# A change to a kernel

A Trainium2 kernel in raw Bass. Each change is traced through the code before it is run; then its result is given, and at the end why.

## The inputs

From the reference program:

~~~python
D_MODEL = 1024
BATCH = 1
SEQ = 512
DEPTH = 2
CHUNK = 64
N_MIXERS = 4
GROUP_WIDTH = D_MODEL // N_MIXERS
MIX_WIDTH = N_MIXERS * GROUP_WIDTH
GM_HEADS = 4
GM_HEAD_DIM = GROUP_WIDTH // GM_HEADS
GM_BLOCK = 128
MLA_HEADS = 4
MLA_NOPE_DIM = 64
MLA_ROPE_DIM = 32
MLA_QK_DIM = MLA_NOPE_DIM + MLA_ROPE_DIM
MLA_V_DIM = GROUP_WIDTH // MLA_HEADS
MLA_Q_RANK = 192
MLA_KV_RANK = 128
ROPE_THETA = 10000.0
ATTN_BLOCK = 128
S5_GROUP = 16
S5_GROUPS = GROUP_WIDTH // S5_GROUP
S5_STATE = 64
S5_DT_MIN = 1e-3
S5_DT_MAX = 1e-1
HG_HEADS = 4
HG_DK = GROUP_WIDTH // HG_HEADS
HG_DV = GROUP_WIDTH // HG_HEADS
D_FF = 2816
CONV_W = 3
DN_ALPHA = (2 * DEPTH) ** 0.25
DN_BETA = (8 * DEPTH) ** -0.25
ADA_SCALE = 0.25
IN_SIZES = (GROUP_WIDTH, GROUP_WIDTH, MLA_Q_RANK, MLA_KV_RANK, MLA_ROPE_DIM,
            GROUP_WIDTH, GROUP_WIDTH, GROUP_WIDTH, GROUP_WIDTH, GROUP_WIDTH)
IN_COLS = sum(IN_SIZES)
IN_SPLITS = tuple(sum(IN_SIZES[:i + 1]) for i in range(len(IN_SIZES) - 1))
~~~

The reference program's inputs, by name, type and shape:

~~~text
x: float32 [1, 512, 1024]
c: float32 [1, 1024]
ln_in_g: float32 [1024]
ln_in_b: float32 [1024]
hg_lb_logits: float32 [2, 256]
w_ada: float32 [2, 1024, 6144]
b_ada: float32 [2, 6144]
w_in: float32 [2, 1024, 2144]
gm_ln_g: float32 [2, 256]
gm_ln_b: float32 [2, 256]
gm_ws: float32 [2, 4, 128, 128]
gm_bs: float32 [2, 4, 128]
mla_q_norm: float32 [2, 192]
mla_kv_norm: float32 [2, 128]
mla_w_uq: float32 [2, 192, 384]
mla_w_ukv: float32 [2, 128, 512]
s5_a_re: float32 [2, 16, 64]
s5_a_im: float32 [2, 16, 64]
s5_b_re: float32 [2, 16, 64, 16]
s5_b_im: float32 [2, 16, 64, 16]
s5_c_re: float32 [2, 16, 16, 64]
s5_c_im: float32 [2, 16, 16, 64]
s5_d: float32 [2, 256]
s5_log_step: float32 [2, 16]
s5_w_glu: float32 [2, 256, 256]
s5_b_glu: float32 [2, 256]
hg_norm_g: float32 [2, 256]
merge_g: float32 [2, 1024]
w_out: float32 [2, 1024, 1024]
ln1_g: float32 [2, 1024]
ln1_b: float32 [2, 1024]
w_up: float32 [2, 1024, 5632]
conv_w: float32 [2, 3, 5632]
conv_b: float32 [2, 5632]
w_down: float32 [2, 2816, 1024]
ln2_g: float32 [2, 1024]
ln2_b: float32 [2, 1024]
~~~

## The kernel

This version passes the check below. Parts that the changes do not touch are left out, as marked.

~~~python
from contextlib import ExitStack
# ... lines 2 to 7 stand in the diff
AX_X = mybir.AxisListType.X
P = 128
D = 1024
T = 512
L = 2
KD = D // P
NB = T // P
CHUNK = 64
NCH = T // CHUNK
# ... lines 17 to 25 left out
ST = 8
# ... lines 27 to 63 stand in the diff
      ("s5_cre", ST * 16), ("s5_cim", ST * 16), ("s5_sre", ST), ("s5_sim", ST), ("s5_sls", ST),
      ("s5_d", CT), ("w_glu", CT * GW), ("b_glu", CT), ("hg_lb", CT * L), ("hg_sel", CT * L), ("hg_g", CT),
# ... lines 66 to 72 stand in the diff
        at[name] = (o, n)
        o += n
    return at, o
# ... lines 76 to 96 stand in the diff
        g2p = sb("g2p", [P, KD])
# ... lines 98 to 104 stand in the diff
            a = taken[0] if at is None else at
            if at is None:
                taken[0] += n
            assert a + n <= SCRATCH, a + n
            return scr[:, a:a + n]
        def tiles(ap, n, w=T):
            return ap.rearrange("p (n w) -> p n w", w=w)
# ... lines 112 to 131 left out
        s50 = taken[0]
# ... lines 133 to 140 left out
        qe = tiles(carve(CT * T, s50 + 3 * CT * T), CT)
        pp = tiles(carve(2 * T, s50 + 8 * T), 2)
# ... lines 143 to 160 stand in the diff
                   "s5_y", "s5_gelu", "s5_glu", "s5_gate", "s5_done"),
            **sems("hg_f", "hg_lnf", "hg_b", "hg_arg", "hg_exp", "hg_ke", "hg_ktr", "hg_ktok", "hg_u", "hg_s", "hg_zero",
                   "hg_larg", "hg_lexp", "hg_lqk", "hg_lmm", "hg_lcp", "hg_omm", "hg_osq", "hg_done"),
            **sems("r_sq", "r_stat", "r_var", "r_sd", "r_diag", "r_bcast", "r_used"),
            **sems("q_mm", "q_out", "k_mm", "k_out", "v_mm", "v_out", "sc_mm", "sc_max", "sc_exp", "sc_norm", "pt_mm", "pt_out",
# ... lines 166 to 171 stand in the diff
            return pa[:, o + a:o + (w if n is None else a + n)]
# ... lines 173 to 175 left out
        def c_f(name, a=0, n=None):
            o, w = CF_AT[name]
            return cf[:, o + a:o + (w if n is None else a + n)]
        ident = c_f("ident")
        ones = c_f("ones")
# ... lines 181 to 187 left out
        def wait_apart(eng, s, value):
            eng.wait_ge(s, value)
            carry[eng]()
        class Chain:
            def __init__(self, eng, s, per_layer):
                self.eng, self.s, self.per, self.l, self.n, self.base = eng, s, per_layer, 0, 0, 0
            def post(self, ins):
                self.n += 1
                ins.then_inc(self.s, 1)
                return ins
            def settle(self):
                self.eng.wait_ge(self.s, self.l * self.per + (self.base + self.n))
# ... lines 200 to 206 left out
            def close(self, ins):
                assert self.per > self.n, self.n
# ... lines 209 to 240 stand in the diff
            sp.wait_ge(S["out_done"], 16)
        @block.tensor
        def _(pe):
            mm = nc.tensor.matmul
            carry[pe] = lambda: mm(banks[7][:, 63:64], ones, ones[:, 0:1], start=True, stop=True)
# ... lines 246 to 252 stand in the diff
                    for k in range(nk):
# ... lines 254 to 285 stand in the diff
                        pe.wait_ge(S["proj_out"], l * NPROJ + U1 + 1)
                    else:
                        pe.wait_ge(S["s5_pin"], l * ST + t)
# ... lines 289 to 301 left out
                for j in range(NPROJ):
# ... lines 303 to 323 left out
                    else:
                        for k in range(KD):
                            last = mm(bank[:, :], w[:, k, :], hm[:, k, :], start=(k == 0), stop=(k == KD - 1))
# ... lines 327 to 337 stand in the diff
                        s5_c(j - 6)
                pe.wait_ge(S["s5_gelu"], l * CT + CT)
                pe.wait_ge(S["proj_out"], l * NPROJ + NPROJ)
# ... lines 341 to 407 left out
                row_stats(qe[:, 0:1, :], 1, P, 76, ones[:, 0:1]).then_inc(S["r_stat"], 1)
                pe.wait_ge(S["r_diag"], l * 7 + 3)
                for r in range(2):
                    last = mm(banks[2 + r][:, :], ones, dg[:, r, :], start=True, stop=True)
                last.then_inc(S["r_bcast"], 1)
                pe.wait_ge(S["r_used"], l * 2 + 1)
                wq = p_a("w_uq").rearrange("p (k h m) -> p k h m", k=2, m=QK)
                ws = p_a("w_uqs").rearrange("p (k h m) -> p k h m", k=2, m=ROPE)
                for h in range(HEADS):
                    if h == 0:
# ... lines 418 to 486 left out
                for g in range(4):
                    last = row_stats(hm[:, 2 * g:2 * g + 2, :], 2, P, 96 + NB * g, ones[:, 0:1])
                last.then_inc(S["r_stat"], 1)
# ... lines 490 to 535 stand in the diff
            carry[v] = lambda: V.memset(idle_col(), 0.0)
            ch = Chain(v, S["dve_chain"], 1024)
            def norm(n):
                v.wait_ge(S["ln_stat"], n)
                mean, sq, var, rstd, mr = (st[:, 4 * i:4 * i + 4] for i in range(5))
                ch.post(V.tensor_scalar(mean, banks[7][:, 64:68], 1.0 / D, None, ALU.mult))
                ch.link(V.tensor_scalar(sq, banks[7][:, 68:72], 1.0 / D, 1e-5, ALU.mult, ALU.add))
                ch.link(V.tensor_tensor(var, mean, mean, ALU.mult))
                ch.link(V.tensor_tensor(var, sq, var, ALU.subtract))
                V.tensor_scalar(var, var, 1e-5, None, ALU.max).then_inc(S["ln_var"], 1)
                v.wait_ge(S["ln_sd"], n)
                ch.link(V.reciprocal(rstd, var))
                ch.link(V.tensor_tensor(mr, mean, rstd, ALU.mult))
                for b in range(NB):
                    ch.post(V.tensor_scalar(dg[:, 0, b * P:(b + 1) * P], ident, rstd[:, b:b + 1], None, ALU.mult))
                for b in range(NB):
                    ins = V.tensor_scalar(dg[:, 1, b * P:(b + 1) * P], ident, mr[:, b:b + 1], None, ALU.mult)
                ins.then_inc(S["ln_diag"], 1)
                v.wait_ge(S["ln_bcast"], n)
                for k in range(KD):
                    ch.post(V.tensor_tensor(xa[:, k, :], xa[:, k, :], banks[0][:, :], ALU.mult))
# ... lines 557 to 562 stand in the diff
                    .then_inc(S["r_var"], 1)
                v.wait_ge(S["r_sd"], n_sd)
                ch.link(V.reciprocal(st[:, dst:dst + width], st[:, dst:dst + width]))
            def diagonals(r, cols, last_inc):
                for b in range(NB):
                    ins = V.tensor_scalar(dg[:, r, b * P:(b + 1) * P], ident, st[:, cols[b]:cols[b] + 1], None, ALU.mult)
                if last_inc:
                    ins.then_inc(S["r_diag"], 1)
# ... lines 571 to 577 stand in the diff
            V.memset(small[:, 91:92], 0.0).then_inc(S["layer_done"], 1)
            with v.Fori(0, L) as l:
                ch.layer(l)
                v.wait_ge(S["ln_x"], (2 * l + 1) * KD)
                v.wait_ge(S["para_in"], 16 * l + 16)
                W = lambda i: sp_[:, i * P:(i + 1) * P]
# ... lines 584 to 628 left out
                        ch.post(V.tensor_scalar(bd[:, r, :, 64 * g:64 * g + 64], src, c_f("pair", g, 1), None, ALU.mult))
                for r, nm in ((0, "s5_cre"), (1, "s5_cim")):
                    src = p_a(nm).rearrange("p (s n) -> p s n", n=16)
# ... lines 632 to 640 left out
                for j in range(L):
                    ins = V.tensor_tensor(small[:, 46 + 2 * j:48 + 2 * j], lg[:, :, j], small[:, 44:46], ALU.subtract)
                ins.then_inc(S["s5_par"], 1)
# ... lines 644 to 646 left out
                ch.link(V.tensor_tensor(small[:, 52:54], small[:, 48:50], small[:, 50:52], ALU.mult))
# ... lines 648 to 655 stand in the diff
                    v.wait_ge(S["s5_b"], l * ST + t + 1)
                    v.wait_ge(S["s5_tab"], l * ST + t + 1)
                    if t:
                        v.wait_ge(S["s5_bp"], l * ST + t)
# ... lines 660 to 677 left out
                def s5_skip(c):
# ... lines 679 to 694 stand in the diff
                                ALU.mult).then_inc(S["ln_par"], 1)
                v.wait_ge(S["proj_out"], l * NPROJ + F1 + 1)
# ... lines 697 to 702 left out
                for c in range(CT):
                    ins = V.tensor_scalar(bc[:, c, :], bc[:, c, :], 2.0 ** -63, None, ALU.max)
# ... lines 705 to 863 left out
                for c in range(CT):
                    for b in range(NB):
                        cols = slice(b * P, (b + 1) * P)
# ... lines 867 to 869 left out
                for c in range(CT):
                    ins = V.tensor_tensor(ym[:, c, :], ym[:, c, :], kc[:, c, :], ALU.mult)
                    ins.then_inc(S["gm_done"], 1)
                rows_rstd(l * 3 + 3, l * 3 + 3, 96, 16, 1.0 / GW, 1e-6, 24)
                for g in range(4):
                    if g >= 2:
                        v.wait_ge(S["r_bcast"], l * 9 + 5 + g - 1)
                    diagonals(g % 2, [24 + 4 * g + b for b in range(NB)], True)
# ... lines 878 to 899 stand in the diff
                        m = i * 4 + r
                        v.wait_ge(S["up_tap"], l * (2 * KF) + i * 4 + r + 1)
                        dst, bank = cv[:, r, :], banks[2 + r]
                        V.scalar_tensor_tensor(dst[:, 1:T], bank[:, 0:T - 1], pb[:, bass.ds(m * 3 + (o + 1), 1)],
                                               dst[:, 1:T], ALU.mult, ALU.add).then_inc(S["up_mid"], 1)
                        v.wait_ge(S["up_mid"], l * (2 * KF) + i * 4 + (r + 1))
                        V.scalar_tensor_tensor(dst[:, 2:T], bank[:, 0:T - 2], pb[:, bass.ds(m * 3 + o, 1)],
                                               dst[:, 2:T], ALU.mult, ALU.add).then_inc(S["up_conv"], 1)
                        if r % 2:
# ... lines 909 to 917 stand in the diff
                ch.close(V.memset(idle_col(), 0.0))
        @block.scalar
        def _(a):
# ... lines 921 to 931 stand in the diff
                for k in range(KD):
                    a.wait_ge(S["ln_normed"], (n - 1) * KD + (k + 1))
# ... lines 934 to 942 stand in the diff
                a.wait_ge(S["para_in"], 16 * l + 16)
                A(W(0), p_a("s5_ls"), ACT.Exp)
                A(small[:, 24:32], p_a("s5_sls"), ACT.Exp).then_inc(S["s5_ang"], 1)
# ... lines 946 to 1046 left out
                a.wait_ge(S["gm_done"], l * CT + CT)
                A(hm[:, 0, :], ym[:, 0, :], ACT.Square)
# ... lines 1049 to 1056 stand in the diff
                        m = i * 4 + r
                        a.wait_ge(S["up_h"], l * KF + i * 2 + (r // 2 + 1))
                        wait_apart(a, S["up_mm"], l * (2 * KF) + i * 4 + r + 1)
                        A(cv[:, r, :], banks[2 + r][:, :], ACT.Identity, scale=pb[:, bass.ds(m * 3 + (o + 2), 1)],
                          bias=pb[:, bass.ds(m + ob, 1)]).then_inc(S["up_tap"], 1)
# ... lines 1062 to 1068 stand in the diff
            G = nc.gpsimd
            carry[g] = lambda: G.tensor_tensor(idle_col(), c_f("half_pi"), c_f("half_pi"), ALU.add)
            g.wait_ge(S["const_in"], 16)
# ... lines 1072 to 1079 left out
            with g.Fori(0, L) as l:
# ... lines 1081 to 1102 left out
                for t in range(ST + 1):
                    if t < ST:
                        add_in(t)
                    if t:
# ... lines 1107 to 1113 stand in the diff
    import concourse.bacc as _bacc
    from concourse.bass_utils import run_bass_kernel_spmd as _run
    a = {k: np.asarray(v) for k, v in inputs.items()}
    def cols(v):
        return np.swapaxes(v.reshape(*v.shape[:-1], -1, P), -1, -2)
    def chunks(w, nk=KD):
        n = w.shape[2] // P
        return w.reshape(L, nk, P, n, P).transpose(0, 3, 2, 1, 4)
# ... lines 1122 to 1125 left out
    krs = np.concatenate([kr[:, :, ROPE // 2:], kr[:, :, :ROPE // 2]], 2)
# ... lines 1127 to 1133 stand in the diff
        return out
# ... lines 1135 to 1167 left out
    pack = lambda names: np.concatenate([par[n].reshape(L, P, w) for n, w in names], 2)
# ... lines 1169 to 1176 left out
    const = {
        "rope_c": rc, "rope_s": rs, "iota": np.tile(t, (P, 1)), "reset": np.tile(t % CHUNK != 0, (P, 1)),
        "ident": np.eye(P), "ones": np.ones((P, P)), "head": head, "nhead": 0.0 - head,
        "pair": np.stack([(p // 16) % 2 == g for g in range(2)], 1), "half_pi": np.full((P, 1), 1.5707963),
        "mask_q": np.tile(p < CHUNK, (P, 1)), "mask_k": np.tile(np.where(p >= CHUNK, NEG, 0.0), (P, 1)),
    }
    s_, t_ = p[:, None], p[None, :]
# ... lines 1184 to 1195 stand in the diff
    for n, v in arrays.items():
# ... lines 1197 to 1200 left out
        args.append(nc.dram_tensor(f"in_{n}", v.shape, mybir.dt.from_np(v.dtype), kind="ExternalInput").ap())
    args.append(nc.dram_tensor("out_0", (P, KD, T), F32, kind="ExternalOutput").ap())
# ... lines 1203 to 1206 left out
~~~

## The check

Each version is built for the chip and then run in the instruction-level simulator with its race detector on. The run must end, and the outputs must be finite and agree with the reference within bounds. A version can fail by a data race, a semaphore race, a deadlock, NaN or inf, wrong values, a read of memory that it has not written, or a refusal by the build. The simulator fills memory that was never written with NaN and refuses most reads of bytes that still belong to an earlier tile.

## Change 1, to the kernel above

~~~diff
--- before.py
+++ after.py
@@ -2,6 +2,7 @@
 import concourse.bass as bass
 from concourse import mybir
 F32 = mybir.dt.float32
+F32R = mybir.dt.float32r
 I32 = mybir.dt.int32
 ALU = mybir.AluOpType
 ACT = mybir.ActivationFunctionType
@@ -27,37 +28,38 @@
 DFF = 2816
 KF = DFF // P
 NP2 = KF // 2
-DK = KF // 2
 ALPHA = (2 * L) ** 0.25
 SCALE = float(QK) ** -0.5
 LEVELS = [32, 16, 8, 4, 2, 1]
 NEG = -1.0e30
 MAGIC = 12582912.0
 TWO_PI = 6.283185
-MOD_A, MOD_B, MOD_C = 16, 24, 8
 (U0, U1, F0, F1, Q0, Q1, I0, I1, G0, G1, CKV, CQ0, CQ1, AV0, AV1, AU0, AU1) = range(17)
 NPROJ = 17
-def chunk_order():
-    order = [("ada", j) for j in range(MOD_A)]
-    b = MOD_A
-    for j in range(NPROJ):
-        order.append(("win", j))
-        for _ in range(2 if j < MOD_B - NPROJ else 1):
-            order.append(("ada", b))
-            b += 1
-    order += [("out", m) for m in range(KD)]
-    order += [("ada", b + m) for m in range(MOD_C)]
-    order += [("up", m) for m in range(2 * KF)]
-    order += [("down", m) for m in range(2 * KD)]
-    return order
-ORDER = chunk_order()
+ORDER = [("win", j) for j in range(NPROJ)] + [("out", m) for m in range(KD)] + \
+    [("up", m) for m in range(2 * KF)] + [("down", k) for k in range(KF)]
 POS = {c: n for n, c in enumerate(ORDER)}
 RING = 4
+AHEAD = RING - 1
+SLOT = KD * P
 NCHUNK = len(ORDER)
 NVIRT = -(-NCHUNK // RING) * RING
 SLOT_TOTAL = [len(range(s, NCHUNK, RING)) for s in range(RING)]
-SCRATCH = 26000
-SLOT = DK * P
+FIRST_OUT, FIRST_UP, FIRST_DOWN = POS[("out", 0)], POS[("up", 0)], POS[("down", 0)]
+NSPLIT = NCHUNK - FIRST_OUT
+SCRATCH = 24064
+MOD_L = 48
+MOD_PRE = MOD_BODY = L * MOD_L // (L + 1)
+MOD_EARLY = 8
+ARING = 2
+assert MOD_PRE * (L + 1) == L * MOD_L and MOD_PRE % ARING == 0
+DOWN_DONE = [KD - 1] + list(range(KD - 1))
+def mods_after(j):
+    if j < MOD_EARLY // 2:
+        return range(2 * j, 2 * j + 2)
+    if 6 <= j < 6 + ST:
+        return range(MOD_EARLY + 3 * (j - 6), MOD_EARLY + 3 * (j - 5))
+    return range(0)
 PA = [("b_ada", 48), ("gm_g", GW), ("gm_b", GW), ("gm_ws", HEADS * P), ("gm_bs", CT * P),
       ("q_norm", 2), ("kv_norm", 1), ("w_uq", 2 * HEADS * QK), ("w_uqs", 2 * HEADS * ROPE), ("w_ukv", 2 * GW),
       ("s5_are", CT * 64), ("s5_aim", CT * 64), ("s5_ls", CT * 64), ("s5_bre", CT * 64), ("s5_bim", CT * 64),
@@ -66,7 +68,7 @@
       ("merge", KD), ("ln1_g", KD), ("ln1_b", KD)]
 PB = [("conv_w", 3 * 2 * KF), ("conv_b", 2 * KF), ("ln2_g", KD), ("ln2_b", KD), ("ln2_a", 1)]
 CF = [("rope_c", T), ("rope_s", T), ("iota", T), ("reset", T), ("ident", P), ("ones", P), ("head", 2), ("nhead", 2),
-      ("pair", 2), ("half_pi", 1), ("mask_q", P), ("mask_k", P), ("levels", 7 * P), ("c", KD), ("lng", KD), ("lnb", KD)]
+      ("pair", 2), ("half_pi", 1), ("mask_q", P), ("mask_k", P), ("levels", 7 * P), ("lng", KD), ("lnb", KD)]
 def offsets(pack):
     at, o = {}, 0
     for name, n in pack:
@@ -76,21 +78,27 @@
 PA_AT, PA_N = offsets(PA)
 PB_AT, PB_N = offsets(PB)
 CF_AT, CF_N = offsets(CF)
-def trunk(nc, x, consts, par_a, par_b, w_ada, w_in, w_out, w_up, w_down, out):
+def trunk(nc, x, consts, c_row, par_a, par_b, w_ada, w_in, w_out, w_up, w_down, out):
     ctx = ExitStack()
     with ctx:
         def sb(name, shape, dt=F32):
             return ctx.enter_context(nc.sbuf_tensor(name, shape, dt))
         banks = [ctx.enter_context(nc.psum_tensor(f"bank{i}", [P, T], F32)) for i in range(8)]
+        def twins(name, shape):
+            with nc.sbuf_tensor(name, shape, F32) as plain:
+                pass
+            return plain, sb(name + "_r", shape, F32R)
         xa = sb("xa", [P, KD, T])
-        hm = sb("hm", [P, KD, T])
-        ym = sb("ym", [P, KD, T])
-        ring = sb("ring", [P, RING, SLOT])
+        hm, hm_r = twins("hm", [P, KD, T])
+        ym, ym_r = twins("ym", [P, KD, T])
+        ring, ring_r = twins("ring", [P, RING, SLOT])
+        ada = sb("ada", [P, ARING, D])
+        silu_c = sb("silu_c", [P, D])
+        mods = sb("mods", [P, L * MOD_L])
         pa = sb("pa", [P, PA_N])
         pb = sb("pb", [P, PB_N])
         cf = sb("cf", [P, CF_N])
-        silu_c = sb("silu_c", [P, KD])
-        mod = sb("mod", [P, 48])
+        mod = sb("mod", [P, 40])
         s1c = sb("s1c", [P, KD])
         s2c = sb("s2c", [P, KD])
         g1p = sb("g1p", [P, KD])
@@ -98,7 +106,7 @@
         ga = sb("ga", [P, 2, KD])
         st = sb("st", [P, 64])
         small = sb("small", [P, 96])
-        scr = sb("scr", [P, SCRATCH])
+        scr, scr_r = twins("scr", [P, SCRATCH])
         idle = sb("idle", [P, 128])
         taken = [0]
         def carve(n, at=None):
@@ -143,18 +151,25 @@
         qk2 = tiles(carve(2 * T, s50 + 12 * T), 2)
         bd = carve(2 * CT * P).rearrange("p (r c n) -> p r c n", r=2, n=P)
         cbd = carve(2 * ST * 32).rearrange("p (r s n) -> p r s n", r=2, n=32)
-        sp_ = carve(12 * P)
+        sp_ = carve(12 * P, s50 + 6 * T)
         dg = tiles(carve(2 * T), 2)
+        yh = tiles(scr_r[:, 0:KD * T], KD)
+        wh0 = KF * T
+        wh = tiles(scr_r[:, wh0:wh0 + RING * SLOT], RING, SLOT)
         hf = tiles(carve(KF * T, 0), KF)
-        cv = tiles(carve(6 * T, KF * T), 6)
-        assert (KF + 6) * T <= taken[0] - 2 * T
+        cv0 = wh0 + RING * SLOT
+        cv = tiles(carve(6 * T, cv0), 6)
+        hs0 = cv0 + 6 * T
+        hs = tiles(scr_r[:, hs0:hs0 + 4 * T], 4)
+        assert hs0 + 4 * T <= taken[0] - 2 * T and taken[0] == SCRATCH
         def sems(*names):
             return {n: ctx.enter_context(nc.semaphore(n)) for n in names}
+        ada_in = [ctx.enter_context(nc.semaphore(f"ada_in{i}")) for i in range(ARING)]
         landed = [ctx.enter_context(nc.semaphore(f"landed{i}")) for i in range(RING)]
         S = {
-            **sems("const_in", "para_in", "parb_in", "x_in", "chunk_used", "layer_done", "mixers_done", "out_done"),
+            **sems("const_in", "para_in", "parb_in", "x_in", "chunk_used", "c_in", "layer_done", "mixers_done", "out_done"),
             **sems("dve_chain", "act_chain", "pool_chain"),
-            **sems("silu_ready", "mod_a", "mod_b", "mod_c", "mod_ready", "ln_par", "ln_sq", "ln_stat", "ln_var", "ln_sd",
+            **sems("silu_ready", "ada_used", "mod_ready", "ln_par", "ln_sq", "ln_stat", "ln_var", "ln_sd",
                    "ln_diag", "ln_bcast", "ln_normed", "ln_x", "h_ready", "resid_mm", "resid"),
             **sems("proj_mm", "proj_out"),
             **sems("s5_ang", "s5_trig", "s5_par", "s5_turn", "s5_tab", "s5_b", "s5_pin", "s5_bp", "s5_pout", "s5_h", "s5_c",
@@ -166,6 +181,7 @@
                    "pv_mm", "mla_done"),
             **sems("gm_var", "gm_sd", "gm_vn", "gm_mm", "gm_done"),
             **sems("up_mm", "up_tap", "up_mid", "up_conv", "up_silu", "up_h"),
+            **sems("w_hi", "w_lo", "y_out", "y_hi", "y_lo", "h_hi", "h_lo", "f_hi", "f_lo", "down_mm"),
         }
         def p_a(name, a=0, n=None):
             o, w = PA_AT[name]
@@ -209,32 +225,38 @@
                 ins.then_inc(self.s, self.per - self.n)
         @block.sync
         def _(sp):
+            sp.dma_start(silu_c[:, :], c_row).then_inc(S["c_in"], 16)
             sp.dma_start(cf[:, :], consts).then_inc(S["const_in"], 16)
             sp.dma_start(xa[:, :, :], x).then_inc(S["x_in"], 16)
+            for i in range(MOD_PRE):
+                if i >= ARING:
+                    sp.wait_ge(S["ada_used"], i - ARING + 1)
+                sp.dma_start(ada[:, i % ARING, :], w_ada[0, i]).then_inc(ada_in[i % ARING], 16)
             with sp.Fori(0, L) as l:
                 sp.wait_ge(S["mixers_done"], l + 1)
                 sp.dma_start(pa[:, :], par_a[l]).then_inc(S["para_in"], 16)
                 def load(n):
                     kind, j = ORDER[n]
                     sp.wait_ge(S["chunk_used"], l * NVIRT + (n + 1))
-                    src = {"ada": w_ada, "win": w_in, "out": w_out, "up": w_up, "down": w_down}[kind]
-                    w = SLOT if kind == "down" else KD * P
-                    sp.dma_start(ring[:, n % RING, 0:w], src[l, j]).then_inc(landed[n % RING], 16)
-                first_up = POS[("up", 0)]
-                for n in range(first_up):
+                    src = {"win": w_in, "out": w_out, "up": w_up, "down": w_down}[kind]
+                    sp.dma_start(ring[:, n % RING, :], src[l, j]).then_inc(landed[n % RING], 16)
+                for n in range(FIRST_UP):
                     load(n)
-                    if n == MOD_A + 4:
+                    if n == 4:
                         sp.wait_ge(S["layer_done"], l + 1)
                         sp.dma_start(pb[:, :], par_b[l]).then_inc(S["parb_in"], 16)
-                used0 = sp.snap(l * NVIRT + (first_up + 1))
+                    for i in mods_after(n):
+                        sp.wait_ge(S["ada_used"], l * MOD_BODY + (MOD_PRE + i - ARING + 1))
+                        sp.dma_start(ada[:, i % ARING, :], w_ada[l + 1, i]).then_inc(ada_in[i % ARING], 16)
+                used0 = sp.snap(l * NVIRT + (FIRST_UP + 1))
                 with sp.Fori(0, NP2) as i:
                     used = sp.snap(used0 + i * 4)
                     need = [used] + [sp.snap(used + r) for r in range(1, 4)]
                     for r in range(4):
-                        n = first_up + r
+                        n = FIRST_UP + r
                         sp.wait_ge(S["chunk_used"], need[r])
-                        sp.dma_start(ring[:, n % RING, 0:KD * P], w_up[l, i * 4 + r]).then_inc(landed[n % RING], 16)
-                for n in range(POS[("down", 0)], NCHUNK):
+                        sp.dma_start(ring[:, n % RING, :], w_up[l, i * 4 + r]).then_inc(landed[n % RING], 16)
+                for n in range(FIRST_DOWN, NCHUNK):
                     load(n)
             sp.wait_ge(S["ln_x"], (2 * L + 1) * KD)
             sp.dma_start(out, xa[:, :, :]).then_inc(S["out_done"], 16)
@@ -246,7 +268,13 @@
             def chunk(l, n):
                 need = l * (16 * SLOT_TOTAL[n % RING]) + 16 * (n // RING + 1)
                 pe.wait_ge(landed[n % RING], need)
-                return ring[:, n % RING, 0:SLOT].rearrange("p (k m) -> p k m", m=P)
+                return ring[:, n % RING, :].rearrange("p (k m) -> p k m", m=P)
+            def parts(n):
+                return [a[:, n % RING, :].rearrange("p (k m) -> p k m", m=P) for a in (wh, ring_r)]
+            def thrice(dst, w_hi, w_lo, x_hi, x_lo, start, stop):
+                first = mm(dst, w_hi, x_hi, start=start, stop=False)
+                mm(dst, w_lo, x_hi, start=False, stop=False)
+                return first, mm(dst, w_hi, x_lo, start=False, stop=stop)
             def row_stats(src, nk, rows, col, rhs):
                 w = rhs.shape[-1]
                 for b in range(NB):
@@ -254,32 +282,27 @@
                         last = mm(banks[7][:, col + w * b:col + w * (b + 1)], src[0:rows, k, b * P:(b + 1) * P],
                                   rhs, start=(k == 0), stop=(k == nk - 1))
                 return last
-            def norm(n):
-                pe.wait_ge(S["ln_sq"], n * KD)
-                row_stats(xa, KD, P, 64, ones[:, 0:1])
-                row_stats(hm, KD, P, 68, ones[:, 0:1]).then_inc(S["ln_stat"], 1)
+            def norm_stats(before, n, k):
+                pe.wait_ge(S["ln_sq"], before * KD + (n + 1))
+                for src, col in ((xa, 64), (hm, 68)):
+                    for b in range(NB):
+                        last = mm(banks[7][:, col + b:col + b + 1], src[:, k, b * P:(b + 1) * P], ones[:, 0:1],
+                                  start=(n == 0 and col + b == 64), stop=(n == KD - 1), skip_group_check=True)
+                if n == KD - 1:
+                    last.then_inc(S["ln_stat"], 1)
+            def norm_spread(n):
                 pe.wait_ge(S["ln_diag"], n)
                 for r in range(2):
                     last = mm(banks[r][:, :], ones, dg[:, r, :], start=True, stop=True)
                 last.then_inc(S["ln_bcast"], 1)
-            def mod_cols(l, j0, j1, bank=7):
-                for j in range(j0, j1):
-                    w = chunk(l, POS[("ada", j)])
-                    for k in range(KD):
-                        last = mm(banks[bank][:, j:j + 1], w[:, k, :], silu_c[:, k:k + 1],
-                                  start=(k == 0), stop=(k == KD - 1))
-                        if k == 0:
-                            last.then_inc(S["chunk_used"], 1)
-                return last
             pe.wait_ge(S["const_in"], 16)
             mm(banks[7][:, 63:64], ones, ones[:, 0:1], start=True, stop=True).then_inc(S["chunk_used"], RING - 1)
-            norm(1)
-            pe.wait_ge(S["silu_ready"], 1)
+            for k in range(KD):
+                norm_stats(0, k, k)
+            norm_spread(1)
             with pe.Fori(0, L) as l:
-                mod_cols(l, 0, MOD_A).then_inc(S["mod_a"], 1)
                 for k in range(KD):
                     pe.wait_ge(S["h_ready"], (2 * l) * KD + (k + 1))
-                b_next = MOD_A
                 def s5_b(t):
                     if t == 0:
                         pe.wait_ge(S["s5_par"], 1 + l)
@@ -327,11 +350,6 @@
                             if k == 0:
                                 last.then_inc(S["chunk_used"], 1)
                     last.then_inc(S["proj_mm"], 1)
-                    n_b = 2 if j < MOD_B - NPROJ else 1
-                    last = mod_cols(l, b_next, b_next + n_b)
-                    if j == NPROJ - 1:
-                        last.then_inc(S["mod_b"], 1)
-                    b_next += n_b
                     if 3 <= j < 3 + ST:
                         s5_b(j - 3)
                     if 6 <= j < 6 + ST:
@@ -490,46 +508,62 @@
                 for g in range(4):
                     pe.wait_ge(S["r_diag"], l * 7 + 4 + g)
                     mm(banks[g][:, :], ones, dg[:, g % 2, :], start=True, stop=True).then_inc(S["r_bcast"], 1)
-                pe.wait_ge(S["r_used"], l * 2 + 2)
                 for m in range(KD):
-                    w = chunk(l, POS[("out", m)])
+                    w_hi, w_lo = parts(FIRST_OUT + m)
+                    pe.wait_ge(S["w_lo"], l * NSPLIT + (m + 1))
                     if m >= 4:
                         pe.wait_ge(S["resid"], (2 * l) * KD + m - 3)
                     for k in range(KD):
-                        last = mm(banks[m % 4][:, :], w[:, k, :], ym[:, k, :], start=(k == 0), stop=(k == KD - 1))
+                        if m == 0:
+                            pe.wait_ge(S["y_lo"], l * KD + (k + 1))
+                        first, last = thrice(banks[m % 4][:, :], w_hi[:, k, :], w_lo[:, k, :], yh[:, k, :],
+                                             ym_r[:, k, :], k == 0, k == KD - 1)
                         if k == 0:
-                            last.then_inc(S["chunk_used"], 1)
+                            first.then_inc(S["chunk_used"], 1)
                     last.then_inc(S["resid_mm"], 1)
-                mod_cols(l, MOD_A + MOD_B, 48, bank=6).then_inc(S["mod_c"], 1)
-                norm(2 * l + 2)
-                wait_apart(pe, S["h_ready"], (2 * l + 1) * KD + KD)
-                first_up = POS[("up", 0)]
+                    if m >= 2:
+                        norm_stats(2 * l + 1, m - 2, m - 2)
+                for k in range(KD - 2, KD):
+                    norm_stats(2 * l + 1, k, k)
+                norm_spread(2 * l + 2)
+                wait_apart(pe, S["h_lo"], l * KD + KD)
                 with pe.Fori(0, NP2) as i:
                     for r in range(4):
-                        n = first_up + r
-                        pe.wait_ge(landed[n % RING],
-                                   l * (16 * SLOT_TOTAL[n % RING]) + i * 16 + 16 * (n // RING + 1))
-                        w = ring[:, n % RING, 0:KD * P].rearrange("p (k m) -> p k m", m=P)
-                        pe.wait_ge(S["up_conv"], l * (2 * KF) + i * 4 + r + 1)
+                        w_hi, w_lo = parts(FIRST_UP + r)
+                        pe.wait_ge(S["w_lo"], l * NSPLIT + i * 4 + (FIRST_UP - FIRST_OUT + r + 1))
+                        pe.wait_ge(S["up_conv"], l * (2 * KF) + i * 4 + (r + 1))
                         for k in range(KD):
-                            last = mm(banks[2 + r][:, :], w[:, k, :], hm[:, k, :], start=(k == 0), stop=(k == KD - 1))
+                            first, last = thrice(banks[2 + r][:, :], w_hi[:, k, :], w_lo[:, k, :], ym_r[:, k, :],
+                                                 hm_r[:, k, :], k == 0, k == KD - 1)
                             if k == 0:
-                                last.then_inc(S["chunk_used"], 1)
+                                first.then_inc(S["chunk_used"], 1)
                         last.then_inc(S["up_mm"], 1)
-                pe.wait_ge(S["up_h"], l * KF + KF + 2)
-                for m in range(KD):
-                    for half in range(2):
-                        w = chunk(l, POS[("down", 2 * m + half)])
-                        if half == 0 and m >= 2:
-                            pe.wait_ge(S["resid"], (2 * l + 1) * KD + m - 1)
-                        for k in range(DK):
-                            last = mm(banks[m % 2][:, :], w[:, k, :], hf[:, half * DK + k, :],
-                                      start=(half == 0 and k == 0), stop=(half == 1 and k == DK - 1))
-                            if k == 0:
-                                last.then_inc(S["chunk_used"], 1)
-                    last.then_inc(S["resid_mm"], 1)
+                def down(k, slot, half, f_need, w_need):
+                    pe.wait_ge(S["f_lo"], f_need)
+                    pe.wait_ge(S["w_lo"], w_need)
+                    w_hi, w_lo = parts(slot)
+                    for m in (DOWN_DONE if k == KF - 1 else range(KD)):
+                        first, last = thrice(banks[m][:, :], w_hi[:, m, :], w_lo[:, m, :], hs[:, half, :],
+                                             hs[:, 2 + half, :], k == 0, k == KF - 1)
+                        if m == (KD - 1 if k == KF - 1 else 0):
+                            first.then_inc(S["chunk_used"], 1)
+                        if k == KF - 1:
+                            last.then_inc(S["resid_mm"], 1)
+                    if k < KF - 1:
+                        last.then_inc(S["down_mm"], 1)
+                w_down0 = FIRST_DOWN - FIRST_OUT
+                pe.wait_ge(S["up_conv"], l * (2 * KF) + (2 * KF + 4))
+                down(0, FIRST_DOWN, 0, l * KF + 1, l * NSPLIT + (w_down0 + 1))
+                with pe.Fori(0, KF // 4) as i:
+                    for r in range(4):
+                        down(1 + r, FIRST_DOWN + 1 + r, (1 + r) % 2, l * KF + i * 4 + (r + 2),
+                             l * NSPLIT + i * 4 + (w_down0 + r + 2))
+                down(KF - 1, NCHUNK - 1, (KF - 1) % 2, l * KF + KF, l * NSPLIT + NSPLIT)
+                pe.wait_ge(S["ln_sq"], (2 * l + 2) * KD + 1)
                 mm(banks[7][:, 63:64], ones, ones[:, 0:1], start=True, stop=True).then_inc(S["chunk_used"], NVIRT - NCHUNK)
-                norm(2 * l + 3)
+                for n, k in enumerate(DOWN_DONE):
+                    norm_stats(2 * l + 2, n, k)
+                norm_spread(2 * l + 3)
         @block.vector
         def _(v):
             V = nc.vector
@@ -557,6 +591,17 @@
                 ch.settle()
                 for k in range(KD):
                     V.tensor_tensor(xa[:, k, :], xa[:, k, :], banks[1][:, :], ALU.subtract).then_inc(S["ln_normed"], 1)
+            def modulation(f, dst):
+                slot = f % ARING
+                v.wait_ge(ada_in[slot], 16 * (f // ARING + 1))
+                V.scalar_tensor_tensor(ada[:, slot, :], ada[:, slot, :], 1.0, silu_c[:, :], ALU.mult, ALU.mult,
+                                       accum_out=dst).then_inc(S["ada_used"], 1)
+            def modulation_body(l, i):
+                slot = i % ARING
+                v.wait_ge(ada_in[slot], l * (16 * MOD_BODY // ARING) + 16 * ((MOD_PRE + i) // ARING + 1))
+                V.scalar_tensor_tensor(ada[:, slot, :], ada[:, slot, :], 1.0, silu_c[:, :], ALU.mult, ALU.mult,
+                                       accum_out=mods[:, bass.ds(l * MOD_BODY + (MOD_PRE + i), 1)])\
+                    .then_inc(S["ada_used"], 1)
             def rows_rstd(n_stat, n_sd, cols, width, inv_n, eps, dst):
                 v.wait_ge(S["r_stat"], n_stat)
                 V.tensor_scalar(st[:, dst:dst + width], banks[7][:, cols:cols + width], inv_n, eps, ALU.mult, ALU.add)\
@@ -571,7 +616,12 @@
             v.wait_ge(S["const_in"], 16)
             V.tensor_scalar(ga[:, :, :], c_f("lng", 0, 2 * KD).rearrange("p (a b) -> p a b", a=2), ALPHA, None, ALU.mult)\
                 .then_inc(S["ln_par"], 1)
+            v.wait_ge(S["silu_ready"], 1)
+            for i in range(2 * KD):
+                modulation(i, mods[:, i:i + 1])
             norm(1)
+            for i in range(2 * KD, MOD_PRE):
+                modulation(i, mods[:, i:i + 1])
             V.memset(small[:, 88:89], 0.0).then_inc(S["up_conv"], 4)
             V.memset(small[:, 89:90], 0.0).then_inc(S["up_h"], 2)
             V.memset(small[:, 90:91], 0.0).then_inc(S["mixers_done"], 1)
@@ -648,8 +698,8 @@
                 sel = p_a("hg_sel").rearrange("p (c j) -> p c j", j=L)
                 ch.link(V.tensor_tensor(lb, small[:, 52:54], sel[:, :, 1], ALU.mult))
                 ch.link(V.tensor_scalar(omlb, lb, -1.0, 1.0, ALU.mult, ALU.add))
-                v.wait_ge(S["mod_a"], l + 1)
-                ch.post(V.tensor_tensor(mod[:, 0:16], banks[7][:, 0:16], p_a("b_ada", 0, 16), ALU.add))
+                v.wait_ge(S["ada_used"], l * MOD_BODY + MOD_PRE)
+                ch.post(V.tensor_tensor(mod[:, 0:16], mods[:, bass.ds(l * MOD_L, 16)], p_a("b_ada", 0, 16), ALU.add))
                 ch.settle()
                 V.tensor_scalar(s1c[:, :], mod[:, 8:16], 1.0, 1.0 / ALPHA, ALU.add, ALU.mult).then_inc(S["mod_ready"], 1)
                 def s5_in(t):
@@ -679,16 +729,22 @@
                     v.wait_ge(S["s5_c"], l * ST + 4 * c + 4)
                     V.scalar_tensor_tensor(ym[:, 4 + c, :], ym[:, 4 + c, :], p_a("s5_d", c, 1), banks[4 + c][:, :],
                                            ALU.mult, ALU.add).then_inc(S["s5_y"], 1)
+                for i in range(MOD_EARLY):
+                    modulation_body(l, i)
                 for t in range(ST + 1):
                     if t < ST:
                         s5_in(t)
+                        for i in range(3):
+                            modulation_body(l, MOD_EARLY + 3 * t + i)
                     if t:
                         s5_out(t - 1)
                 s5_skip(0)
                 s5_skip(1)
-                v.wait_ge(S["mod_b"], l + 1)
-                ch.post(V.tensor_tensor(mod[:, 16:40], banks[7][:, 16:40], p_a("b_ada", 16, 24), ALU.add))
-                ch.settle()
+                v.wait_ge(S["ada_used"], l * MOD_BODY + (MOD_PRE + MOD_BODY))
+                ch.post(V.tensor_tensor(mod[:, 16:40], mods[:, bass.ds(l * MOD_L + 16, 24)], p_a("b_ada", 16, 24), ALU.add))
+                ch.post(V.tensor_tensor(g2p[:, :], mods[:, bass.ds(l * MOD_L + 40, 8)], p_a("b_ada", 40, 8), ALU.add))
+                ch.settle()
+                ch.post(V.tensor_scalar(g2p[:, :], g2p[:, :], 1.0, None, ALU.add))
                 ch.post(V.tensor_scalar(g1p[:, :], mod[:, 16:24], 1.0, None, ALU.add))
                 V.tensor_scalar(s2c[:, :], mod[:, 32:40], 1.0, 1.0 / ALPHA, ALU.add, ALU.mult).then_inc(S["mod_ready"], 1)
                 V.tensor_scalar(ga[:, :, :], p_a("ln1_g", 0, 2 * KD).rearrange("p (a b) -> p a b", a=2), ALPHA, None,
@@ -878,22 +934,32 @@
                 for g in range(4):
                     v.wait_ge(S["r_bcast"], l * 9 + 5 + g + 1)
                     for c in range(2):
-                        ins = V.scalar_tensor_tensor(ym[:, 2 * g + c, :], ym[:, 2 * g + c, :], p_a("merge", 2 * g + c, 1),
-                                                     banks[g][:, :], ALU.mult, ALU.mult)
-                ins.then_inc(S["r_used"], 1)
+                        V.scalar_tensor_tensor(ym[:, 2 * g + c, :], ym[:, 2 * g + c, :], p_a("merge", 2 * g + c, 1),
+                                               banks[g][:, :], ALU.mult, ALU.mult).then_inc(S["y_out"], 1)
+                for k in range(KD):
+                    v.wait_ge(S["y_hi"], l * KD + (k + 1))
+                    V.tensor_tensor(ym_r[:, k, :], ym[:, k, :], yh[:, k, :].bitcast(F32), ALU.subtract)\
+                        .then_inc(S["y_lo"], 1)
                 for m in range(KD):
                     v.wait_ge(S["resid_mm"], (2 * l) * KD + m + 1)
                     V.scalar_tensor_tensor(xa[:, m, :], banks[m % 4][:, :], g1p[:, m:m + 1], xa[:, m, :], ALU.mult, ALU.add)\
                         .then_inc(S["resid"], 1)
-                v.wait_ge(S["mod_c"], l + 1)
-                ch.post(V.tensor_tensor(mod[:, 40:48], banks[6][:, 40:48], p_a("b_ada", 40, 8), ALU.add))
-                ch.settle()
-                V.tensor_scalar(g2p[:, :], mod[:, 40:48], 1.0, None, ALU.add).then_inc(S["mixers_done"], 1)
+                V.memset(small[:, 90:91], 0.0).then_inc(S["mixers_done"], 1)
                 norm(2 * l + 2)
                 v.wait_ge(S["parb_in"], 16 * l + 16)
                 v.wait_ge(S["ln_x"], (2 * l + 2) * KD)
                 V.tensor_scalar(ga[:, :, :], p_b("ln2_g", 0, 2 * KD).rearrange("p (a b) -> p a b", a=2), p_b("ln2_a"),
                                 None, ALU.mult).then_inc(S["ln_par"], 1)
+                for k in range(KD):
+                    v.wait_ge(S["h_ready"], (2 * l + 1) * KD + (k + 1))
+                    V.tensor_copy(ym_r[:, k, :], hm[:, k, :]).then_inc(S["h_hi"], 1)
+                    if k:
+                        v.wait_ge(S["h_hi"], l * KD + k)
+                        V.tensor_tensor(hm_r[:, k - 1, :], hm[:, k - 1, :], ym_r[:, k - 1, :].bitcast(F32), ALU.subtract)\
+                            .then_inc(S["h_lo"], 1)
+                v.wait_ge(S["h_hi"], l * KD + KD)
+                V.tensor_tensor(hm_r[:, KD - 1, :], hm[:, KD - 1, :], ym_r[:, KD - 1, :].bitcast(F32), ALU.subtract)\
+                    .then_inc(S["h_lo"], 1)
                 with v.Fori(0, NP2) as i:
                     o = PB_AT["conv_w"][0]
                     for r in range(4):
@@ -909,9 +975,18 @@
                             v.wait_ge(S["up_silu"], l * KF + i * 2 + (r // 2 + 1))
                             V.tensor_tensor(hf[:, bass.ds(i * 2 + r // 2, 1), :].rearrange("p a t -> p (a t)"),
                                             cv[:, r - 1, :], cv[:, 4 + r // 2, :], ALU.mult).then_inc(S["up_h"], 1)
-                for m in range(KD):
-                    v.wait_ge(S["resid_mm"], (2 * l + 1) * KD + m + 1)
-                    V.scalar_tensor_tensor(xa[:, m, :], banks[m % 2][:, :], g2p[:, m:m + 1], xa[:, m, :], ALU.mult, ALU.add)\
+                def inner_low(half, tile, need):
+                    v.wait_ge(S["f_hi"], need)
+                    V.tensor_tensor(hs[:, 2 + half, :], tile, hs[:, half, :].bitcast(F32), ALU.subtract).then_inc(S["f_lo"], 1)
+                inner_low(0, hf[:, 0, :], l * KF + 1)
+                with v.Fori(0, KF // 4) as i:
+                    for r in range(4):
+                        inner_low((1 + r) % 2, hf[:, bass.ds(i * 4 + (1 + r), 1), :].rearrange("p a t -> p (a t)"),
+                                  l * KF + i * 4 + (r + 2))
+                inner_low((KF - 1) % 2, hf[:, KF - 1, :], l * KF + KF)
+                for n, m in enumerate(DOWN_DONE):
+                    v.wait_ge(S["resid_mm"], (2 * l + 1) * KD + (n + 1))
+                    V.scalar_tensor_tensor(xa[:, m, :], banks[m][:, :], g2p[:, m:m + 1], xa[:, m, :], ALU.mult, ALU.add)\
                         .then_inc(S["resid"], 1)
                 norm(2 * l + 3)
                 V.memset(small[:, 94:95], 0.0).then_inc(S["layer_done"], 1)
@@ -921,11 +996,11 @@
             A = nc.scalar.activation
             carry[a] = lambda: A(idle_col(), c_f("half_pi"), ACT.Identity)
             ch = Chain(a, S["act_chain"], 256)
-            def norm(n, sources):
-                for k in range(KD):
-                    if sources is not None:
-                        a.wait_ge(S["resid"], sources + (k + 1))
-                    A(hm[:, k, :], xa[:, k, :], ACT.Square).then_inc(S["ln_sq"], 1)
+            def norm_square(before, n, k):
+                if before is not None:
+                    a.wait_ge(S["resid"], before + (n + 1))
+                A(hm[:, k, :], xa[:, k, :], ACT.Square).then_inc(S["ln_sq"], 1)
+            def norm(n):
                 a.wait_ge(S["ln_var"], n)
                 A(st[:, 8:12], st[:, 8:12], ACT.Sqrt).then_inc(S["ln_sd"], 1)
                 a.wait_ge(S["ln_par"], n)
@@ -934,9 +1009,16 @@
                     A(xa[:, k, :], xa[:, k, :], ACT.Identity, scale=ga[:, 0, k:k + 1], bias=ga[:, 1, k:k + 1])\
                         .then_inc(S["ln_x"], 1)
             a.wait_ge(S["const_in"], 16)
-            A(silu_c[:, :], c_f("c"), ACT.Silu).then_inc(S["silu_ready"], 1)
+            a.wait_ge(S["c_in"], 16)
+            A(silu_c[:, :], silu_c[:, :], ACT.Silu).then_inc(S["silu_ready"], 1)
             a.wait_ge(S["x_in"], 16)
-            norm(1, None)
+            for k in range(KD):
+                norm_square(None, k, k)
+            norm(1)
+            def weights_high(l, q):
+                n = FIRST_OUT + q
+                a.wait_ge(landed[n % RING], l * (16 * SLOT_TOTAL[n % RING]) + 16 * (n // RING + 1))
+                A(wh[:, n % RING, :], ring[:, n % RING, :], ACT.Identity).then_inc(S["w_hi"], 1)
             with a.Fori(0, L) as l:
                 ch.layer(l)
                 W = lambda i: sp_[:, i * P:(i + 1) * P]
@@ -1049,8 +1131,15 @@
                 A(hm[:, 1, :], ym[:, 1, :], ACT.Square).then_inc(S["r_sq"], 1)
                 a.wait_ge(S["r_var"], l * 3 + 3)
                 A(st[:, 24:40], st[:, 24:40], ACT.Sqrt).then_inc(S["r_sd"], 1)
-                a.wait_ge(S["r_used"], l * 2 + 2)
-                norm(2 * l + 2, (2 * l) * KD)
+                for q in range(AHEAD):
+                    weights_high(l, q)
+                for k in range(KD):
+                    a.wait_ge(S["y_out"], l * KD + (k + 1))
+                    A(yh[:, k, :], ym[:, k, :], ACT.Identity).then_inc(S["y_hi"], 1)
+                for m in range(KD):
+                    weights_high(l, AHEAD + m)
+                    norm_square((2 * l) * KD, m, m)
+                norm(2 * l + 2)
                 o, ob = PB_AT["conv_w"][0], PB_AT["conv_b"][0]
                 with a.Fori(0, NP2) as i:
                     for r in range(4):
@@ -1062,7 +1151,32 @@
                         if r % 2:
                             a.wait_ge(S["up_conv"], l * (2 * KF) + i * 4 + r + 1 + 4)
                             A(cv[:, 4 + r // 2, :], cv[:, r, :], ACT.Silu).then_inc(S["up_silu"], 1)
-                norm(2 * l + 3, (2 * l + 1) * KD)
+                        n = FIRST_UP + AHEAD + r
+                        a.wait_ge(landed[n % RING], l * (16 * SLOT_TOTAL[n % RING]) + i * 16 + 16 * (n // RING + 1))
+                        A(wh[:, n % RING, :], ring[:, n % RING, :], ACT.Identity).then_inc(S["w_hi"], 1)
+                def inner_high(half, tile, need):
+                    if need is not None:
+                        wait_apart(a, S["down_mm"], need)
+                    A(hs[:, half, :], tile, ACT.Identity).then_inc(S["f_hi"], 1)
+                w_down0 = FIRST_DOWN - FIRST_OUT
+                wait_apart(a, S["up_h"], l * KF + (KF + 2))
+                inner_high(0, hf[:, 0, :], None)
+                inner_high(1, hf[:, 1, :], None)
+                with a.Fori(0, KF // 4 - 1) as i:
+                    for r in range(4):
+                        n = FIRST_DOWN + AHEAD + r
+                        inner_high(r % 2, hf[:, bass.ds(i * 4 + (2 + r), 1), :].rearrange("p a t -> p (a t)"),
+                                   l * (KF - 1) + i * 4 + (r + 1))
+                        a.wait_ge(landed[n % RING], l * (16 * SLOT_TOTAL[n % RING]) + i * 16 + 16 * (n // RING + 1))
+                        A(wh[:, n % RING, :], ring[:, n % RING, :], ACT.Identity).then_inc(S["w_hi"], 1)
+                done = KF // 4 * 4 - 4 + 2
+                for k in range(done, KF):
+                    inner_high(k % 2, hf[:, k, :], l * (KF - 1) + (k - 1))
+                    if k - 2 + AHEAD < KF:
+                        weights_high(l, w_down0 + k - 2 + AHEAD)
+                for n, k in enumerate(DOWN_DONE):
+                    norm_square((2 * l + 1) * KD, n, k)
+                norm(2 * l + 3)
                 ch.close(A(idle_col(), c_f("half_pi"), ACT.Identity))
         @block.gpsimd
         def _(g):
@@ -1107,7 +1221,19 @@
                         add_out(t - 1)
                 G.memset(att[:, :, :], 0.0)
                 G.memset(sbd[:, :, :], 0.0).then_inc(S["hg_zero"], 1)
+                def weights_low(n, need):
+                    g.wait_ge(S["w_hi"], need)
+                    G.tensor_tensor(ring_r[:, n % RING, :], ring[:, n % RING, :], wh[:, n % RING, :].bitcast(F32), ALU.subtract)\
+                        .then_inc(S["w_lo"], 1)
+                for q in range(KD + AHEAD):
+                    weights_low(FIRST_OUT + q, l * NSPLIT + (q + 1))
                 modulate(l, 1, s2c, mod[:, 24:32])
+                q0 = KD + AHEAD
+                with g.Fori(0, (NSPLIT - q0) // 4) as i:
+                    for r in range(4):
+                        weights_low(FIRST_OUT + q0 + r, l * NSPLIT + i * 4 + (q0 + r + 1))
+                for q in range(q0 + (NSPLIT - q0) // 4 * 4, NSPLIT):
+                    weights_low(FIRST_OUT + q, l * NSPLIT + (q + 1))
                 ch.close(G.memset(idle_col(), 0.0))
 def kernel(**inputs):
     import numpy as np
@@ -1127,7 +1253,6 @@
     win = np.concatenate([cu, df, dq, di, dg, ckv, cq[:, :, :QH], kr, cq[:, :, QH:], krs, av, au], 2)
     up = a["w_up"].reshape(L, D, 2, KF, P).transpose(0, 1, 3, 2, 4).reshape(L, D, 2 * DFF)
     pairs = lambda v: v.reshape(*v.shape[:-1], 2, KF, P).swapaxes(-3, -2).reshape(*v.shape[:-1], 2 * DFF)
-    down = a["w_down"].reshape(L, 2, DK, P, KD, P).transpose(0, 4, 1, 3, 2, 5)
     def pad(v):
         out = np.zeros((L, P, v.shape[2]), np.float32)
         out[:, :v.shape[1]] = v
@@ -1184,12 +1309,13 @@
     const["levels"] = np.stack([(s_ // (2 * w) == t_ // (2 * w)) & (s_ % (2 * w) < w) & (t_ % (2 * w) >= w)
                                 for w in LEVELS] + [s_ == t_], 1)
     const = {k: v.astype(np.float32) for k, v in const.items()}
-    const.update(c=cols(a["c"][0]), lng=cols(a["ln_in_g"]), lnb=cols(a["ln_in_b"]))
+    const.update(lng=cols(a["ln_in_g"]), lnb=cols(a["ln_in_b"]))
     consts = np.concatenate([const[n].reshape(P, w) for n, w in CF], 1)
     arrays = {
         "x": np.swapaxes(a["x"][0].T.reshape(KD, P, T), 0, 1), "consts": consts,
-        "par_a": pack(PA), "par_b": pack(PB), "w_ada": chunks(a["w_ada"]), "w_in": chunks(win),
-        "w_out": chunks(a["w_out"]), "w_up": chunks(up), "w_down": down.reshape(L, 2 * KD, P, DK, P),
+        "c_row": np.broadcast_to(a["c"], (P, D)), "par_a": pack(PA), "par_b": pack(PB),
+        "w_ada": a["w_ada"].swapaxes(1, 2).reshape(L + 1, MOD_BODY, P, D), "w_in": chunks(win),
+        "w_out": chunks(a["w_out"]), "w_up": chunks(up), "w_down": a["w_down"].reshape(L, KF, P, D),
     }
     nc = _bacc.Bacc("TRN2", target_bir_lowering=False, num_devices=1)
     args = []
~~~

### Trace

1. The diff, in order.
 - Constants: `ORDER` drops the "ada" chunks, and "down" becomes 22 chunks of width `SLOT` = 1024. `SCRATCH` is 24064.
 - `cf` loses "c". `twins` gives `hm`, `ym`, `ring` and `scr` a second F32R handle. `ada`, `silu_c` and `mods` are new or larger, and `sp_` is overlaid at `s50 + 6 * T`.
 - New views `yh`, `wh`, `hs`; new semaphores `w_hi`, `w_lo`, `y_out`, `y_hi`, `y_lo`, `h_hi`, `h_lo`, `f_hi`, `f_lo`, `down_mm`, `ada_used`, `ada_in`, `c_in`.
 - Sync: `ada` loads before and inside the layer loop.
 - Tensor: `thrice`, `norm_stats`, `norm_spread`, out/up/down rewritten; the wait `r_used, l * 2 + 2` removed.
 - Vector: modulation, `y_out` in place of `ins.then_inc(S["r_used"], 1)`, splits, down evacuation from eight banks.
 - Scalar: `weights_high`, `inner_high`; its `r_used` wait removed. GpSimd: `weights_low`. Host: arrays reshaped.

2. Space, in fp32 columns. `xa`, `hm`, `ym` and `ring` are 4 x 4096 = 16384; `ada` 2048, `silu_c` 1024, `mods` 96. The printed `PA` entries sum to 4337, `PB` to 193, `CF` to 3479. `mod` and the small tables take 40+32+16+64+96 = 248; `scr` 24064, `idle` 128. The total is 52001 columns, 208004 bytes, against about 208 KiB after the DMA scratch that the Trainium skill's SBUF page describes. It fits by about 4,800 bytes if the second handle of each pair takes the freed address, as `twins` is written to obtain.

3. Ring counts. `NCHUNK` = 17+8+44+22 = 91, `NVIRT` = 92, `SLOT_TOTAL` = [23, 23, 23, 22]. `chunk_used` starts at 3. Load 3 needs 4, which is chunk 0 begun. Load 20 needs 21, so chunk 17 begun and chunk 16 finished. In layer 1 load 0 needs 93 = 3 + 90 begun, and its slot last held chunk 88, finished. Load 2 needs 95, which the bump of 1 gives after chunk 90. The counts hold.

4. Can the modulation loads lock the sync queue? `w_ada` is (3, 32, 128, 1024). Body load i waits `ada_used` for l * 32 + 31 + i. After ring load 1, ada load 3 needs 34, so body items 0 and 1 consumed; Vector reaches those in the early loop ahead of the S5 loop. After ring load 6, ada load 10 needs item 8, consumed after `s5_in(0)`, which needs `s5_b` posted at tensor j = 3. Ring chunks 0 to 6 were already issued by then. The middle trip t = 4 needs tensor j = 7 with chunk 10 loaded. The last item, 31, follows `s5_in(7)`. The `ada_in` threshold 16 * ((32 + i) // 2 + 1), plus 256 per layer, matches 16 loads per slot and layer. No cycle here.

5. The weight split: is `wh` overwritten while Tensor reads it? Scalar waits `landed` for chunk n, whose DMA waited until chunk n-4 was finished. GpSimd waits `w_hi` q+1 and Tensor waits `w_lo`. GpSimd covers 11 + 15 x 4 + 3 = 74 = `NSPLIT`. Scalar covers 3 + 8, then 44 (through chunk 71), then 16 (through 87), then 88, 89 and 90, also 74. The handoff is closed.

6. Bank 7 now holds norm statistics as they accumulate and also down output m = 7. The single `start` is on column 64; it clears the bank's bits, so columns 65 to 71 overwrite at first, as the Trainium skill's PSUM page states. The start on column 63 is issued before the first `norm_stats` and after `ln_sq` reaches (2l+2)*8+1. That needs `resid` for m = 7, the first entry of `DOWN_DONE`. Bank 7 is therefore evacuated first.

7. Down stage. `down_mm` rises 21 per layer. `inner_high` for k waits l * 21 + k - 1, which is use k-2 of that half finished. Vector's low half waits `f_hi`, behind the same point. `up_conv` at l * 44 + 48 includes the initial 4. These agree.

8. Out stage. Vector issues all eight merges, each raising `y_out`; Scalar forms `yh` and raises `y_hi`; Vector writes `ym_r` and raises `y_lo`; Tensor waits `y_lo` before each k at m = 0. Banks 0 to 3 are free by then, because the `y_lo` instructions follow all merges in Vector's queue. Chunk 20's wait on Scalar needs chunk 17 begun, and that only needs `y_lo` 1. The removed `r_used` waits are replaced as data orderings within this stage.

9. Is `r_used` still waited for elsewhere? The semaphore remains in `sems`. The tensor block keeps, in the unchanged MLA part, `last.then_inc(S["r_bcast"], 1)` followed by `pe.wait_ge(S["r_used"], l * 2 + 1)`. No hunk lies between old lines 350 and 490, so this wait survives with its factor 2.

10. How many increments did a layer have? The old kernel waited for l*2+1 in MLA and l*2+2 after the merge, whose last instruction raised it by one. The earlier increment is on a left-out Vector line. The passing thresholds fix it at one per layer before the merge: fewer would have left the l*2+2 waits unmet, and more would let the layer-end waits pass before the merge finished. The total was 2 per layer.

11. After the change the merge instruction raises `y_out` instead. The left-out region has no hunk, so one increment per layer remains.
 - l = 0: the wait needs 1, the first increment gives 1, and it passes.
 - l = 1: the wait needs 3. Layer 0 left 1, and layer 1's MLA increment gives 2.
 - No later instruction adds another, and with L = 2 this trip is always reached.
 Tensor stops inside MLA of layer 1, so Vector and Scalar then wait for matmuls that never come.

12. Remaining place: the `sp_` overlay. Its S5 neighbours in the `s50` region are on left-out lines, so whether a live S5 buffer shares those columns cannot be settled. Against the previous layer's `cv` and `hs` it is ordered, since Scalar's first write to `W(0)` follows its own `norm(2 * l + 3)`.

13. Forecast: no race or refusal appears in the printed layer 0 code, apart from the unseen overlay. The certain fault on every schedule is the kept wait `r_used >= 3` in layer 1 against a maximum of 2. The run is expected to hang there.

Verdict before the run: it deadlocks (chance of passing: 4 in 100).

### Result

The version deadlocked.

~~~text
DeadlockException: Deadlock detected!
simulate(): machine quiescent with 9 timeline(s) still parked — deadlock:
  Core 0: PE waits for DVE, DVE waits for PE.
  The program has branches, so an instruction said to be still to come may never run.
  Core 0: PE is stuck at I-1655 (EventSemaphore, just before kernel.py:440): r_used (Sem176) is 2 and must be >= 3. DVE I-3944 (TensorScalarPtr, kernel.py:862) adds 1 on each pass of its loop, and DVE is stuck in that loop at I-3959.
  Core 0: DVE is stuck at I-3959 (TensorTensor, kernel.py:872): q_mm (Sem177) is 4 and must be >= 5. PE I-1659 (Matmult, kernel.py:442) adds 1 on each pass of its loop, and PE is stuck in that loop at I-1655; 3 more instructions would add to it.
  Core 0: PL is stuck at I-5936 (TensorTensor, kernel.py:1226): w_hi (Sem202) is 74 and must be >= 75. ACT I-5232 (Activation, kernel.py:1021) adds 1 on each pass of its loop, and ACT is stuck in that loop at I-5049; 21 more instructions would add to it.
  Core 0: SP is stuck at I-6137 (FusedRegOps, just before kernel.py:242): chunk_used (Sem110) is 112 and must be >= 113. PE I-953 (Matmult, kernel.py:349) adds 1 on each pass of its loop, and PE is stuck in that loop at I-1655; 35 more instructions would add to it.
  Core 0: ACT is stuck at I-5049 (Activation, kernel.py:109
~~~

## Trying a fix

Steps 9 to 11 found it: PE is stuck with `r_used` at 2 needing 3, while DVE waits for `q_mm` 5. The kept threshold must count one increment per layer, so it becomes `l + 1`; restoring a second increment would serve no other printed wait.

~~~diff
--- before.py
+++ after.py
@@ -429,5 +429,5 @@
                     last = mm(banks[2 + r][:, :], ones, dg[:, r, :], start=True, stop=True)
                 last.then_inc(S["r_bcast"], 1)
-                pe.wait_ge(S["r_used"], l * 2 + 1)
+                pe.wait_ge(S["r_used"], l + 1)
                 wq = p_a("w_uq").rearrange("p (k h m) -> p k h m", k=2, m=QK)
                 ws = p_a("w_uqs").rearrange("p (k h m) -> p k h m", k=2, m=ROPE)
~~~

The wait now needs 1 in layer 0 and 2 in layer 1, exactly the increments that the message shows DVE making. Layer 0 already completed under the same wait, and the patch changes no space or other count. The remaining risk is what the hang hid: a wrong threshold later in layer 1, or wrong values from the split matmuls or the `sp_` overlay. Those counts were traced and appear to agree. Chance of passing: 88 in 100.

The patched version passed the check.

The run confirms that `l + 1` is a threshold that the remaining increments meet, and that nothing the hang had hidden fails the check; the patched version was not run on a chip. The patch cures the fault: the wait still follows this layer's own increment. It gives up no overlap and no part of the change, and no other printed wait on `r_used` remains to mend.

## Why change 1 failed

The rule comes from the code: on a semaphore that, as here, is only ever raised, for a wait that has to follow its own trip's increment, the threshold's factor per trip must equal the increments per trip if it is to hold for any number of trips. A larger factor is never met on some later trip, if the loop runs long enough, and with a smaller one the wait can pass before that increment. Before the change the merge's own increment kept the factor 2 true, although the wait stands in another part of the layer. A chip would hang too: nothing can raise the semaphore far enough, and the Trainium skill's page on debugging hangs lists unsatisfiable semaphore waits as a cause (not run).

The trace in hindsight. The trace's forecast was right, and steps 9 to 11 decided it.

Step 8 is false in "that only needs `y_lo` 1": chunk 17 also waits for `w_lo` at `l * NSPLIT + 1`, and so for `w_hi`. Scalar issues that `weights_high` earlier, so no cycle arises.

Step 10 inferred the earlier increment from thresholds, its line being left out; the message confirms it. Step 12 left the `sp_` overlay open, and step 2 rested on `twins` sharing an address. The patched version keeps both and passed, which settles them for the simulator. The counts of 74 chunks and 208004 bytes hold on recount.

To carry over. When a change takes an increment off a semaphore used in a loop, find every remaining wait on it, also outside the hunks, and compare its factor per trip with the increments left, taking the second trip by hand.
